# A change to a kernel

A Trainium2 kernel in raw Bass. Each change is traced through the code before it is run; then its result is given, and at the end why.

## The inputs

From the reference program:

~~~python
D_MODEL = 1024
BATCH = 1
SEQ = 128
DEPTH = 1
DEC_BATCH = 1
DEC_SEQ = 2048
PAST_LEN = 128
GRID_W = 64
D_HYENA = 512
D_RET = 512
N_RET_HEADS = 4
RET_HEAD_DIM = D_RET // N_RET_HEADS
RET_CHUNK = 128
SHORT_CONV = 3
FILTER_EMB = 33
FILTER_HIDDEN = 64
N_EXPERTS = 16
EC_CAPACITY_FACTOR = 2
D_EXPERT = 1024
ROPE_BASE = 10000.0
EPS = 1e-6
IN_COLS = 3 * D_HYENA + 4 * D_RET + 2 * D_MODEL
kernel_name = "hybrid_hyena_retention_ec_dit_step"
F32 = jnp.float32
~~~

The reference program's inputs, by name, type and shape:

~~~text
x_prompt: float32 [1, 128, 1024]
x_sample: float32 [1, 2048, 1024]
state_ret_fwd: float32 [1, 1, 4, 128, 128]
state_ret_bwd: float32 [1, 1, 4, 128, 128]
c: float32 [1, 1024]
c_ctx: float32 [1024]
w_mod: float32 [1, 1024, 6144]
b_mod: float32 [1, 6144]
norm1_g: float32 [1, 1024]
w_in: float32 [1, 1024, 5632]
hy_conv_w: float32 [1, 3, 1536]
hy_conv_b: float32 [1, 1536]
hy_f_w1: float32 [1, 33, 64]
hy_f_b1: float32 [1, 64]
hy_f_freq: float32 [1, 64]
hy_f_w2: float32 [1, 64, 64]
hy_f_b2: float32 [1, 64]
hy_f_w3: float32 [1, 64, 1024]
hy_decay: float32 [1, 1024]
hy_bias: float32 [1, 512]
ret_decay_fwd: float32 [1, 4]
ret_decay_bwd: float32 [1, 4]
ret_gn_g: float32 [1, 512]
w_hy_o: float32 [1, 512, 1024]
w_ret_o: float32 [1, 512, 1024]
w_out: float32 [1, 1024, 1024]
norm2_g: float32 [1, 1024]
w_router: float32 [1, 1024, 16]
w_e_gate: float32 [1, 16, 1024, 1024]
w_e_up: float32 [1, 16, 1024, 1024]
w_e_down: float32 [1, 16, 1024, 1024]
norm_f_g: float32 [1024]
~~~

## The kernel

This version passes the check below. Parts that the changes do not touch are left out, as marked.

~~~python
import numpy as np
import concourse.bass as bass
from concourse import mybir
from contextlib import ExitStack
F32 = mybir.dt.float32
I32 = mybir.dt.int32
BF16 = mybir.dt.bfloat16
F32R = mybir.dt.float32r
ALU = mybir.AluOpType
ACT = mybir.ActivationFunctionType
AX = mybir.AxisListType
P = 128
DM = 1024
KT = DM // P
LAT, CTX = 2048, 128
NLAT = LAT // P
NT = NLAT + 1
TOK = LAT + CTX
DH = 512
CB = DH // P
HEADS, HD = 4, 128
# ... lines 22 to 29 left out
        self.sem = sem
# ... lines 31 to 34 left out
    def at(self, rnd, step):
        return (rnd + 2) * self.k + self.steps.index(step) + 1
# ... lines 37 to 55 left out
    sb = lambda n, sh, dt=F32: ctx.enter_context(nc.sbuf_tensor(f"{phase}_{n}", sh, dt))
    pb = lambda n, sh: ctx.enter_context(nc.psum_tensor(f"{phase}_{n}", sh, F32))
    def sem(n):
        s["own"].append(s["stack"].enter_context(nc.semaphore(f"{phase}_{n}")))
        return s["own"][-1]
# ... lines 61 to 64 left out
        for sem in each if isinstance(each, list) else [each]:
            sp.sem_inc(sem, HAD)
def retire(sp, s):
    for sem in s["last"]:
        sp.sem_clear(sem)
def take(v, k):
    return bass.ds(v, k)
def constants():
# ... lines 73 to 102 left out
    for p in range(PAIRS):
        for b in range(2):
            kk = 2 * p + b
            ph = -2 * np.pi * (n2[:, None] * (kk + 0.5) / 4096 + n2[:, None] * k2[None, :] / N2)
            cs, sn = np.cos(ph), np.sin(ph)
# ... lines 108 to 149 left out
def phase_filters(nc, d, s):
# ... lines 151 to 156 left out
    with ExitStack() as ctx:
        sb, pb, sem, counted = makers(nc, ctx, s, "filters")
        wm = sb("wm", [P, WB, KT, 512])
        cond = sb("cond", [P, KT, 2])
# ... lines 161 to 164 left out
        parts = sb("parts", [P, 2, 512])
# ... lines 166 to 172 left out
        dec = sb("dec", [P, 4, DH])
# ... lines 174 to 196 left out
        PM, AM = counted("pe_mod", ["parts"]), counted("act_mod", ["parts"])
# ... lines 198 to 204 left out
        with nc.Block() as block:
            @block.sync
            def _(sp):
# ... lines 208 to 214 left out
                sp.dma_start(cond[:], d["cond"]).then_inc(ls, 16)
                sp.dma_start(sel[:], d["sel"]).then_inc(lc, 16)
                def chunk(t):
                    if t >= WB:
                        sp.wait_ge(PM.sem, PM.at(t - WB, "parts"))
# ... lines 220 to 225 left out
                for n in range(2):
                    for h in range(2):
                        sp.dma_start(dec[64 * h:64 * h + 64, 3 * n, :], d["decay"][h ^ n:(h ^ n) + 1, :].partition_broadcast(64))\
                          .then_inc(ld, 16)
                    sp.dma_start(dec[:, n + 1, :], d["decay"][n:n + 1, :].partition_broadcast(P)).then_inc(ld, 16)
# ... lines 231 to 235 left out
                for p in range(NP):
                    if p in PARTS and PARTS[p] + WB < CH:
                        chunk(PARTS[p] + WB)
                    if p % 2 == 1:
# ... lines 240 to 245 stand in the diff
                sp.dma_start(d["cspec"].rearrange("a p c -> p a c"), cspec[:]).then_inc(outs, 16)
                for h in range(2):
                    sp.wait_ge(kst[h], 16 * 4 + HAD)
# ... lines 249 to 251 left out
            def _(pe):
                for steps in (PL, PM, PR, PT, PS):
# ... lines 254 to 261 left out
                def mod_parts(t):
                    pe.wait_ge(wld[t % WB], 16 * (t // WB + 1))
                    pe.wait_ge(AM.sem, AM.at(t - 1, "parts"))
# ... lines 265 to 267 left out
                    mm.then_inc(*PM.inc("parts"))
                def mod_row(t):
                    pe.wait_ge(AM.sem, AM.at(t, "parts"))
                    pe.wait_ge(AR.sem, AR.at(t - 1, "row"))
                    pe.matmul(pmt[0:2, :], sel[:], parts[:, t % 2, :], start=True, stop=True).then_inc(*PR.inc("row"))
# ... lines 273 to 336 left out
            def _(act):
# ... lines 338 to 341 left out
                act.activation(scond[:, :, 0:2], cond[:], ACT.Silu).then_inc(silu, 1)
                act.wait_ge(bar, 4)
                def argument(n):
# ... lines 345 to 347 left out
                    act.activation(arg[:, at:at + m], pa[:, b, 0:m], ACT.Identity,
                                   bias=fb[:, n // 5:n // 5 + 1], scale=fcol[:, 1:2]).then_inc(*AL.inc(f"a{n}"))
# ... lines 350 to 354 left out
                def envelope(t):
# ... lines 356 to 358 left out
                    act.activation(env[:, t % 4, :], dec[:, which, :], ACT.Exp, scale=negt[:, t:t + 1]).then_inc(*AE.inc("env"))
                def spectrum(t):
                    act.wait_ge(PS.sem, PS.at(t, "spec"))
                    if t < N2:
                        act.wait_ge(kst[t // 4 % 2], 16 * (t // 8) + HAD)
                        act.activation(spec[:, t // 4 % 2, t % 4, :], ps[:, t % 2, :], ACT.Copy).then_inc(*AS.inc("spec"))
                    else:
                        act.activation(cspec[:, t - N2, :], ps[:, t % 2, :], ACT.Copy).then_inc(*AS.inc("spec"))
                def mod_parts(t):
                    act.wait_ge(PM.sem, PM.at(t, "parts"))
                    act.wait_ge(PR.sem, PR.at(t - 2, "row"))
                    act.activation(parts[:, t % 2, :], pm, ACT.Copy).then_inc(*AM.inc("parts"))
                def mod_row(t):
                    act.wait_ge(PR.sem, PR.at(t, "row"))
                    act.activation(mrow[:, 512 * t:512 * t + 512], pmt[0:2, :], ACT.Copy).then_inc(*AR.inc("row"))
# ... lines 374 to 412 left out
            def _(v):
# ... lines 414 to 420 left out
                def reduced(n):
# ... lines 422 to 424 left out
                    v.tensor_scalar(r, a, float(1 / (2 * np.pi)), ROUND, ALU.mult, ALU.add).then_inc(*VL.inc(f"r{n}"))
# ... lines 426 to 450 left out
                v.scalar_tensor_tensor(dec[:], dec[:], -1.0, dec[:], ALU.mult, ALU.max).then_inc(bar, 1)
# ... lines 452 to 476 left out
def layout(x):
# ... lines 478 to 487 left out
    o["w_qkvg"] = c(w[:, :, 1536:3584].reshape(KT, P, 4, 512).transpose(2, 1, 0, 3))
# ... lines 489 to 497 left out
    o["state_f"] = c(x["state_ret_fwd"][0, 0].transpose(1, 0, 2).reshape(P, 512))
# ... lines 499 to 505 left out
    gate, up = (x[n][0].reshape(NE, KT, P, KT, P).transpose(0, 3, 2, 1, 4).reshape(NE, KT, P, DM)
                for n in ("w_e_gate", "w_e_up"))
# ... lines 508 to 523 stand in the diff
    v.wait_ge(done_a, 1)
    v.tensor_scalar(w, y, 1.0, None, ALU.add).then_inc(done_v, 1)
    v.wait_ge(done_a, 2)
# ... lines 527 to 537 left out
    v.scalar_tensor_tensor(lg[:], raw[:], 0.0, e, ALU.min, ALU.subtract).then_inc(done_v, 1)
def log_decays_scalar(act, tmp, done_a, done_v):
    a, y, w, r = (tmp[:, n, :] for n in range(4))
    act.wait_ge(done_v, 1)
    act.activation(y, a, ACT.Exp, scale=-1.0).then_inc(done_a, 1)
    act.wait_ge(done_v, 2)
    act.activation(r, w, ACT.Ln).then_inc(done_a, 1)
# ... lines 545 to 553 stand in the diff
        xn = sb("xn", [P, DM])
# ... lines 555 to 572 stand in the diff
        expo = sb("expo", [P, 2])
        zeta = sb("zeta", [P, 8])
        dec = sb("dec", [P, 8])
# ... lines 576 to 588 stand in the diff
        sst = [sem(f"st_state{h}") for h in range(2)]
        kst = [sem(f"st_kvb{h}") for h in range(2)]
        fin = sem("st_final")
        ca, cv, cs = sem("decay_act"), sem("decay_dve"), sem("consts")
        AF = counted("act_front", ["square", "sqrt", "xn"] + [f"h{k}" for k in range(KT // 2)] + ["high"])
        VF = counted("dve_front", ["rstd"] + [f"h{k}" for k in range(KT // 2, KT)] + ["low"])
        PF = counted("pe_front", ["xT"])
        PB = counted("pe_back", ["q", "k", "v", "g", "qkT", "kvf", "kvb"])
        AB = counted("act_back", ["v", "silu", "qT", "kT", "kvb"])
        VB = counted("dve_back", ["qc", "qs1", "qs2", "q", "kc", "ks1", "ks2", "k",
                                         "s0", "s1", "s2", "s3"])
        GB = counted("pool_back", ["vzf", "vzb", "gs"])
        LOOP = NLAT - 2
        with nc.Block() as block:
            @block.sync
            def _(sp):
                had(sp, hst, qst, vst, kst, sst)
# ... lines 606 to 612 stand in the diff
                def load_rope(t, h):
                    sp.wait_ge(VB.sem, VB.at(t - 2, "k"))
                    sp.dma_start(rope[:, h].rearrange("p a b -> p (a b)"), d["rope"][take(t, 1)])\
                      .then_inc(rld[h], 16)
                def stores(t, h, more):
                    context = isinstance(t, int) and t == NLAT
                    sp.wait_ge(AF.sem, AF.at(t, "h3"))
                    sp.wait_ge(VF.sem, VF.at(t, "h7"))
                    sp.dma_start(d["hT"][:, :, take(t * P, P)], hT[:]).then_inc(hst, 16)
                    if more:
                        load_x(t + 2, h)
                    if not context:
                        sp.wait_ge(VB.sem, VB.at(t - 1, "s3"))
                        sp.dma_start(d["state"][take(t, 1)], state[:, h, :]).then_inc(sst[h], 16)
                    if more:
                        load_rope(t + 2, h)
                    sp.wait_ge(AB.sem, AB.at(t, "v"))
                    sp.dma_start(d["v"][take(t, 1)], vs[:, h, :]).then_inc(vst[h], 16)
                    sp.wait_ge(GB.sem, GB.at(t, "gs"))
                    sp.dma_start(d["gs"][take(t, 1)], gs[:, h, :]).then_inc(vst[h], 16)
                    sp.wait_ge(AB.sem, AB.at(t, "kT"))
                    sp.dma_start(d["qkT"][take(t, 1)], qkT[:, h].rearrange("p a b -> p (a b)")).then_inc(qst[h], 16)
                    sp.wait_ge(AB.sem, AB.at(t, "kvb"))
                    if context:
                        sp.dma_start(d["new_b"].rearrange("e p c -> p e c"),
                                     kvb[:, h, :].rearrange("p (e c) -> p e c", e=HEADS)).then_inc(kst[h], 16)
                        sp.wait_ge(VB.sem, VB.at(t, "s3"))
                        sp.dma_start(d["new_f"].rearrange("e p c -> p e c"),
# ... lines 641 to 656 stand in the diff
                for t in range(LOOP, NT):
                    stores(t, t % 2, t + 2 < NT)
                for h in range(2):
# ... lines 660 to 663 left out
                    sp.wait_ge(sst[h], 16 * (NLAT // 2) + HAD)
# ... lines 665 to 668 left out
            def _(pe):
                PF.give(pe)
                PB.give(pe)
                def front(t, h):
                    pe.wait_ge(AF.sem, AF.at(t, "xn"))
                    pe.wait_ge(AF.sem, AF.at(t - 1, "h3"))
                    pe.wait_ge(VF.sem, VF.at(t - 1, "h7"))
                    for k in range(KT):
                        mm = pe.transpose(tp[:, P * k:P * k + P], xn[:, P * k:P * k + P], s["ident"][:])
                    mm.then_inc(*PF.inc("xT"))
                def project(t, h, n, name):
                    pe.wait_ge(w_dve, 4 * n + 4)
# ... lines 681 to 684 left out
                def back_1(t, h):
                    pe.wait_ge(AF.sem, AF.at(t, "high"))
                    pe.wait_ge(VF.sem, VF.at(t, "low"))
                    pe.wait_ge(VB.sem, VB.at(t - 1, "q"))
                    project(t, h, 0, "q")
                    pe.wait_ge(VB.sem, VB.at(t - 1, "k"))
                    project(t, h, 1, "k")
                def back_2(t, h):
                    pe.wait_ge(VB.sem, VB.at(t - 1, "s3"))
                    project(t, h, 2, "v")
                    pe.wait_ge(AB.sem, AB.at(t - 1, "kvb"))
# ... lines 696 to 701 left out
                    mm.then_inc(*PB.inc("qkT"))
                    for n, name in enumerate(("kvf", "kvb")):
                        pe.wait_ge(GB.sem, GB.at(t, ("vzf", "vzb")[n]))
                        pe.wait_ge(AB.sem, AB.at(t, ("v", "silu")[n]))
                        for e in range(HEADS):
                            mm = pe.matmul(pq[2 + n][:, P * e:P * e + P], qk[:, 1, P * e:P * e + P],
                                           vz[:, n, P * e:P * e + P], start=True, stop=True)
                        mm.then_inc(*PB.inc(name))
                front(0, 0)
                with pe.Fori(0, LOOP // 2, 1) as i:
                    for h in range(2):
                        back_1(i * 2 + h, h)
                        front(i * 2 + (h + 1), 1 - h)
                        back_2(i * 2 + h, h)
                for t in range(LOOP, NT):
                    back_1(t, t % 2)
                    if t + 1 < NT:
                        front(t + 1, (t + 1) % 2)
                    back_2(t, t % 2)
            @block.scalar
# ... lines 722 to 735 stand in the diff
                    act.activation(xn[:], x[:, h, :], ACT.Square, scale=DM ** -0.5, accum_out=ssq[:, h:h + 1])\
# ... lines 737 to 744 stand in the diff
                    for m in range(KT // 2):
                        act.activation(hT[:, m, :], tp[:, P * m:P * m + P], ACT.Identity,
                                       bias=s["shift1"][:, m, cond:cond + 1], scale=s["scale1"][:, m, cond:cond + 1])\
                           .then_inc(*AF.inc(f"h{m}"))
                    act.wait_ge(AF.sem, AF.at(t, "h3"))
                    act.wait_ge(VF.sem, VF.at(t, "h7"))
# ... lines 751 to 756 stand in the diff
                    act.wait_ge(GB.sem, GB.at(t - 2, "vzb"))
                    act.activation(vs[:, h, :], pq[2][:], ACT.Copy).then_inc(*AB.inc("v"))
                    act.wait_ge(PB.sem, PB.at(t, "g"))
                    act.activation(gs[:, h, :], pq[3][:], ACT.Silu).then_inc(*AB.inc("silu"))
                    act.wait_ge(PB.sem, PB.at(t, "qkT"))
                    act.wait_ge(qst[h], 16 * k + HAD)
                    for n, name in enumerate(("qT", "kT")):
                        act.activation(qkT[:, h, n, :], qt[n][:], ACT.Copy).then_inc(*AB.inc(name))
# ... lines 765 to 776 stand in the diff
                    back_1(i * 2 + 1, 1, i)
                for t in range(LOOP, NT):
                    if t + 1 < NT:
                        front(t + 1, (t + 1) % 2, int(t + 1 == NT - 1), (t + 1) // 2)
                    back_1(t, t % 2, t // 2)
            @block.vector
            def _(v):
# ... lines 784 to 805 stand in the diff
                def turn(t, h, k, n, name):
                    v.wait_ge(PB.sem, PB.at(t, name))
                    if n == 0:
                        v.wait_ge(rld[h], 16 * (k + 1))
                    v.wait_ge(PB.sem, PB.at(t - 1, "kvb" if n else "qkT"))
                    v.wait_ge(VB.sem, VB.at(t, "q") if n else VB.at(t - 1, "k"))
                    heads = lambda a: a.rearrange("p (e c) -> p e c", e=HEADS)
                    v.tensor_tensor(heads(cosm[:]), heads(pq[n][:]),
                                    rope[:, h, 2 * n, :].unsqueeze(1).broadcast_to([P, HEADS, P]), ALU.mult)\
                     .then_inc(*VB.inc(name + "c"))
                    part = lambda a: a.rearrange("p (e g u c) -> p e g u c", e=HEADS, g=2, u=2)
                    sin = rope[:, h, 2 * n + 1, :].rearrange("p (g u c) -> p g u c", g=2, u=2)
# ... lines 818 to 822 left out
                    v.tensor_tensor(qk[:, n, :], cosm[:], sinm[:], ALU.add).then_inc(*VB.inc(name))
                def back_1(t, h, k):
                    turn(t, h, k, 0, "q")
                    turn(t, h, k, 1, "k")
# ... lines 827 to 832 stand in the diff
                        cut = slice(P * e, P * e + P)
                        if context:
                            v.tensor_copy(kvf[:, cut], pq[2][:, cut]).then_inc(*VB.inc(f"s{e}"))
                        else:
                            v.wait_ge(VB.sem, VB.at(t - 1, f"s{e}"))
# ... lines 838 to 866 stand in the diff
                    for n, name in enumerate(("vzf", "vzb")):
                        g.tensor_tensor(vz[:, n, :].rearrange("p (e c) -> p e c", e=HEADS),
                                        vs[:, h, :].rearrange("p (e c) -> p e c", e=HEADS),
                                        zeta[:, 4 * n:4 * n + 4].unsqueeze(2).broadcast_to([P, HEADS, P]), ALU.mult)\
                         .then_inc(*GB.inc(name))
                    g.wait_ge(AB.sem, AB.at(t, "silu"))
                    g.tensor_tensor(gs[:, h, :], gs[:, h, :], gn[:], ALU.mult).then_inc(*GB.inc("gs"))
                with g.Fori(0, NLAT // 2, 1) as i:
                    for h in range(2):
                        back(i * 2 + h, h, i)
                back(NLAT, 0, NLAT // 2)
# ... lines 878 to 882 left out
def phase_hyena_in(nc, d, s):
    GR = N2 // 4
    NB = len(COLUMNS)
    with ExitStack() as ctx:
        sb, pb, sem, counted = makers(nc, ctx, s, "hyin")
        hh = sb("hT_high", [P, KT, TOK], F32R)
        hl = sb("hT_low", [P, KT, TOK], F32R)
        raw = sb("w_hy", [P, KT, P])
        wh = sb("w_high", [P, 2, KT, P], F32R)
        wl = sb("w_low", [P, 2, KT, P], F32R)
# ... lines 893 to 900 left out
        HALF = KT // 2
        staged = [c[:, 0, :], c[:, 1, :], z[:], u[:]]
        PIECES = [(b, HALF * g) for b in range(NB) for g in range(2)]
# ... lines 904 to 915 left out
        ldc = sem("ld_hyc")
# ... lines 917 to 934 left out
        with nc.Block() as block:
            @block.sync
            def _(sp):
                had(sp, xst, cst, ust)
                sp.dma_start(conv[:], d["conv"].rearrange("i p z k -> p i z k")).then_inc(ldc, 16)
                sp.dma_start(f1[:], d["f1u"]).then_inc(ldc, 16)
                def weights(i, m):
                    sp.wait_ge(VW.sem, VW.at(i, f"w{m - 1}") if m else VW.at(i - 1, "w2"))
                    sp.dma_start(raw[:], d["w_hy"][i, :, m]).then_inc(wld, 16)
# ... lines 944 to 975 left out
            def _(pe):
                for steps in (PZ, PT, PS):
                    steps.give(pe)
                pe.wait_ge(ldc, 32)
# ... lines 980 to 1027 left out
            def _(act):
# ... lines 1029 to 1031 left out
                def split(i, m):
                    slot = (3 * i + m) % 2
                    act.wait_ge(wld, i * 48 + 16 * (m + 1))
                    act.wait_ge(PZ.sem, PZ.at(i, "z04") if m == 2 else PZ.at(i - 1, zs[m + 1][4]))
                    act.activation(wh[:, slot].rearrange("p a b -> p (a b)"), raw[:].rearrange("p a b -> p (a b)"),
                                   ACT.Copy).then_inc(*AW.inc(f"w{m}"))
# ... lines 1038 to 1083 left out
            def _(v):
# ... lines 1085 to 1087 left out
                def split(i, m):
                    slot = (3 * i + m) % 2
                    v.wait_ge(AW.sem, AW.at(i, f"w{m}"))
                    flat = lambda a: a.rearrange("p a b -> p (a b)")
                    v.tensor_tensor(flat(wl[:, slot]), flat(raw[:]), flat(wh[:, slot]).bitcast(F32), ALU.subtract)\
                     .then_inc(*VW.inc(f"w{m}"))
                def turned(i, g):
                    if g == GR:
                        v.wait_ge(PT.sem, PT.at(i, "TC"))
                        v.wait_ge(cst, 16 * i + HAD)
                        v.tensor_copy(uc[:], pt[:, 0, 0:P]).then_inc(*VT.inc("TC"))
                        return
                    v.wait_ge(PT.sem, PT.at(i, f"T{g}"))
                    v.wait_ge(PS.sem, PS.at(i, f"S{g - 2}") if g >= 2 else PS.at(i - 1, f"S{g + GR - 2}"))
                    v.tensor_copy(ut[:, g % 2, :], pt[:, g % 2, 0:256]).then_inc(*VT.inc(f"T{g}"))
# ... lines 1103 to 1144 left out
def phase_middle(nc, d, s):
    SL = 4
# ... lines 1147 to 1151 left out
    with ExitStack() as ctx:
        sb, pb, sem, counted = makers(nc, ctx, s, "middle")
# ... lines 1154 to 1171 left out
        qkT = sb("qkT5", [P, SL, 2, 512])
        vv = sb("v5", [P, SL, 512])
        gs = sb("gs5", [P, SL, 512])
        sf = sb("sf5", [P, SL, 512])
        kvb = sb("kvb5", [P, SL, 512])
# ... lines 1177 to 1182 left out
        dec = sb("dec5", [P, 8])
# ... lines 1184 to 1191 left out
        lg = s["lg"]
# ... lines 1193 to 1195 left out
        py, pcr, pcy = bank[:, 0:4, :], bank[:, 0:2, :], bank[:, 4, :]
# ... lines 1197 to 1209 left out
        ldc = sem("ld_c5")
        ld = [sem(f"ld_chunk{m}") for m in range(SL)]
        st = [sem(f"st_yret{h}") for h in range(2)]
        ca, cv, cs = sem("decay_act5"), sem("decay_dve5"), sem("consts5")
# ... lines 1214 to 1223 left out
        with nc.Block() as block:
# ... lines 1225 to 1305 left out
                def front(t):
                    m = t % SL
                    pe.wait_ge(ldp[m], 48 * (t // SL + 1))
                    for b in range(2):
                        rows = slice(64 * b, 64 * b + 64)
                        pe.wait_ge(AS.sem, AS.at(t - 1, f"k{b}"))
                        mm = pe.matmul(pk[:, b, :], tg[rows, m, P:2 * P], ks[rows, m, :], start=True, stop=True)
                    mm.then_inc(*PS.inc("k"))
                    for b in range(2):
                        rows = slice(64 * b, 64 * b + 64)
                        pe.wait_ge(VS.sem, VS.at(t - 1, f"a{b}"))
                        mm = pe.matmul(pu[:, b, :], tg[rows, m, 0:P], us[rows, m, :], start=True, stop=True)
                    mm.then_inc(*PS.inc("u"))
# ... lines 1319 to 1407 left out
            def _(act):
                for steps in (AS, AB, AD, AY):
                    steps.give(act)
                def front(t):
                    act.wait_ge(PS.sem, PS.at(t, "k"))
                    for b in range(2):
                        act.wait_ge(VS.sem, VS.at(t - 2, f"a{b}"))
                        act.activation(kk[:, t % 2, b, :], pk[:, b, :], ACT.Copy).then_inc(*AS.inc(f"k{b}"))
# ... lines 1416 to 1436 left out
                for n in range(2):
                    for e in range(HEADS):
                        act.activation(xi[:, n, e, :], dist[:, 2 + n, :], ACT.Exp,
                                       scale=lg[:, 4 * n + e:4 * n + e + 1]).then_inc(cs, 1)
# ... lines 1441 to 1456 left out
            def _(v):
# ... lines 1458 to 1480 left out
                def norm(r):
                    m, h = r % SL, r % 2
                    v.wait_ge(AD.sem, AD.at(r, "std"))
                    v.reciprocal(rstd[:, h, :], rstd[:, h, :]).then_inc(*VB.inc("rstd"))
                    v.wait_ge(VB.sem, VB.at(r, "rstd"))
                    v.wait_ge(PY.sem, PY.at(r - 2, "yT"))
                    for e in range(HEADS):
                        cut = slice(P * e, P * e + P)
                        v.tensor_scalar(on[:, h, cut], pO[:, cut], mv[:, h, e, 0:1], rstd[:, h, e:e + 1],
                                        ALU.subtract, ALU.mult).then_inc(*VB.inc(f"n{e}"))
                    v.wait_ge(VB.sem, VB.at(r, "n3"))
                    v.tensor_tensor(y[:, h, :], on[:, h, :], gs[:, m, :], ALU.mult).then_inc(*VB.inc("y"))
# ... lines 1493 to 1548 left out
            def _(g):
# ... lines 1550 to 1553 left out
                def front(r):
                    m, h = r % SL, r % 2
                    g.wait_ge(ld[m], 80 * (r // SL) + (48 if r == NLAT else 80))
                    g.wait_ge(PO.sem, PO.at(r - 2, "o"))
                    for n, name in enumerate(("qf", "qb")):
                        g.tensor_tensor(qx[:, h, n, :], qkT[:, m, 0, :], xi[:, n].rearrange("p e c -> p (e c)"),
                                        ALU.mult).then_inc(*GF.inc(name))
                def state(r):
# ... lines 1562 to 1575 left out
def phase_merge(nc, d, s):
    HC = KT // 2
    NB, BW = len(BLOCKS), BLOCKS[0][1]
    ROUNDS = 2 * NB
    with ExitStack() as ctx:
        sb, pb, sem, counted = makers(nc, ctx, s, "merge")
        raw = sb("w_gates", [P, 2, KT, P])
        wh = sb("w_gates_high", [P, HC, 2, KT, P], F32R)
        wl = sb("w_gates_low", [P, HC, 2, KT, P], F32R)
# ... lines 1585 to 1597 left out
        py = pb("py6", [P, 2, 2, 512])
# ... lines 1599 to 1613 left out
        with nc.Block() as block:
# ... lines 1615 to 1775 left out
            def _(v):
# ... lines 1777 to 1788 left out
                def split_gates(c, j):
                    flat = lambda a: a.rearrange("p a b -> p (a b)")
# ... lines 1791 to 1793 left out
                def split_projections(c):
                    flat = lambda a: a.rearrange("p a b c -> p (a b c)")
# ... lines 1796 to 1847 left out
ROW = DM + NE
def phase_out(nc, d, s):
    LOOP = NLAT - 2
    with ExitStack() as ctx:
        sb, pb, sem, counted = makers(nc, ctx, s, "out")
        wh = sb("w_out_high", [P, KT, DM], F32R)
        wl = sb("w_out_low", [P, KT, DM], F32R)
# ... lines 1855 to 1857 left out
        scale = sb("scale2", [P, 2, DM])
# ... lines 1859 to 1876 left out
        ldw = sem("ld_w6")
        PIECES = [(512 * j, k) for j in range(2) for k in range(0, KT, 2)]
        wld = [sem(f"ld_wout{j}") for j in range(len(PIECES))]
        w_act, w_dve = sem("w_high_ready"), sem("w_split")
# ... lines 1881 to 1884 left out
        cv = sem("consts6")
# ... lines 1886 to 1893 left out
        with nc.Block() as block:
            @block.sync
            def _(sp):
                had(sp, xst, rst)
                def load(t, h, at):
                    sp.wait_ge(VF.sem, VF.at(t - 2, "low"))
                    sp.dma_start(mT[:, h], d["merged"][:, :, take(at, P)]).then_inc(mld[h], 16)
                def load_x(t, h, k):
                    sp.wait_ge(VB.sem, VB.at(t - 2, "h2a"))
                    sp.wait_ge(xst[h], 16 * k + HAD)
                    sp.dma_start(x[:, h, :], d["xs"][take(t, 1)]).then_inc(ld[h], 16)
# ... lines 1905 to 1946 left out
                def front(t, h, k):
                    pe.wait_ge(AF.sem, AF.at(t, "high"))
                    pe.wait_ge(VF.sem, VF.at(t, "low"))
                    pe.wait_ge(VA.sem, VA.at(t - 2, "t1"))
                    for j in range(2):
                        cols = slice(512 * j, 512 * j + 512)
                        for q in range(KT):
                            if q % 2 == 0:
                                pe.wait_ge(w_dve, 4 * j + q // 2 + 1)
                            mm = product(pe, po[:, h, cols], (mh[:, h, q, :], ml[:, h, q, :]), (wh[:, q, cols], wl[:, q, cols]),
                                         q == 0, q == KT - 1)
                    mm.then_inc(*PF.inc("o"))
# ... lines 1959 to 1988 left out
            def _(act):
# ... lines 1990 to 1993 left out
                def front(t, h, k):
                    act.wait_ge(mld[h], 16 * (k + 1))
                    act.wait_ge(PF.sem, PF.at(t - 2, "o"))
                    act.activation(mh[:, h].rearrange("p a b -> p (a b)"),
                                   mT[:, h].rearrange("p a b -> p (a b)"), ACT.Copy).then_inc(*AF.inc("high"))
                def norm(t, h):
                    act.wait_ge(VA.sem, VA.at(t, "x"))
                    act.activation(junk[:], x[:, h, :], ACT.Square, scale=DM ** -0.5, accum_out=ssq[:, h:h + 1])\
                       .then_inc(*AB.inc("sq"))
                    act.wait_ge(AB.sem, AB.at(t, "sq"))
                    act.activation(ssq[:, h:h + 1], ssq[:, h:h + 1], ACT.Sqrt, bias=eps[:]).then_inc(*AB.inc("std"))
                def turned(t, h):
                    act.wait_ge(PB.sem, PB.at(t, "hT"))
                    act.wait_ge(PR.sem, PR.at(t - 2, "r"))
                    act.activation(hT[:, h, 0:4].rearrange("p a b -> p (a b)"), tp[:, 0:512], ACT.Copy)\
                       .then_inc(*AB.inc("hT"))
# ... lines 2010 to 2035 left out
            def _(v):
# ... lines 2037 to 2039 left out
                def front(t, h):
                    v.wait_ge(AF.sem, AF.at(t, "high"))
                    v.tensor_tensor(ml[:, h].rearrange("p a b -> p (a b)"), mT[:, h].rearrange("p a b -> p (a b)"), mh[:, h].rearrange("p a b -> p (a b)").bitcast(F32),
                                    ALU.subtract).then_inc(*VF.inc("low"))
# ... lines 2044 to 2061 left out
                def norm(t, h, k, n):
                    v.wait_ge(AB.sem, AB.at(t, "std"))
                    v.reciprocal(ssq[:, h:h + 1], ssq[:, h:h + 1]).then_inc(*VB.inc("rstd"))
                    if slot(t, h) < 2:
                        v.wait_ge(rst[h], 16 * k + HAD)
                    v.wait_ge(VB.sem, VB.at(t, "rstd"))
                    v.scalar_tensor_tensor(row[:, slot(t, h), 0:DM], x[:, h, :], ssq[:, h:h + 1], scale[:, n, :],
                                           ALU.mult, ALU.mult).then_inc(*VB.inc("h2a"))
                    v.wait_ge(VB.sem, VB.at(t, "h2a"))
                    v.tensor_tensor(row[:, slot(t, h), 0:DM], row[:, slot(t, h), 0:DM], shift[:, n, :], ALU.add).then_inc(*VB.inc("h2"))
                def turned(t, h):
                    v.wait_ge(PB.sem, PB.at(t, "hT"))
                    v.wait_ge(PR.sem, PR.at(t - 2, "r"))
                    v.tensor_copy(hT[:, h, 4:8].rearrange("p a b -> p (a b)"), tp[:, 512:DM]).then_inc(*VB.inc("hT"))
# ... lines 2076 to 2117 left out
RINGS = {"gu": 4, "d": 4}
STAGES = {"gu": 4, "d": KT}
# ... lines 2120 to 2125 left out
def phase_experts(nc, d, s):
    DIGITS = 15
    with ExitStack() as ctx:
        sb, pb, sem, counted = makers(nc, ctx, s, "experts")
        raw = {kind: sb(f"w_raw_{kind}", [P, STAGES[kind], DM]) for kind in STAGES}
        wh = {kind: sb(f"w_high_{kind}", [P, RINGS[kind], DM], F32R) for kind in RINGS}
        wl = {kind: sb(f"w_low_{kind}", [P, RINGS[kind], DM], F32R) for kind in RINGS}
# ... lines 2133 to 2153 left out
        xs = sb("xg", [P, 3, ROW])
# ... lines 2155 to 2179 left out
        ldc, ldb, lds = sem("ld_c9"), sem("ld_band"), sem("ld_seg")
        rld = {kind: [sem(f"ld_raw_{kind}{j}") for j in range(STAGES[kind])] for kind in STAGES}
# ... lines 2182 to 2208 left out
        SPOTS = 12
        SPOT = [*range(9), *range(5), *range(9, 12)]
        ldf = sem("ld_final")
        xld = [sem(f"ld_xacc{m}") for m in range(SPOTS)]
# ... lines 2213 to 2236 left out
        with nc.Block() as block:
# ... lines 2238 to 2261 left out
            def _(pe):
# ... lines 2263 to 2300 left out
                def column(e, h, f, name, to):
                    w = place(f"{name}{f}")[1] % RINGS["gu"]
                    high, low = wh["gu"], wl["gu"]
# ... lines 2304 to 2309 left out
                def down(e, f):
                    w, j = f % RINGS["d"], f % 2
                    high, low = wh["d"], wl["d"]
# ... lines 2313 to 2361 left out
            def _(act):
# ... lines 2363 to 2366 left out
                def split(e, at):
                    name = STREAM[at]
                    kind, n = place(name)
                    r = n % STAGES[kind]
                    act.wait_ge(rld[kind][r], e * (16 * COUNT[kind] // STAGES[kind]) + 16 * (n // STAGES[kind] + 1))
                    act.wait_ge(PW.sem, PW.at(*back(e, kind, n - RINGS[kind])))
                    act.activation(wh[kind][:, n % RINGS[kind], :], raw[kind][:, r, :], ACT.Copy).then_inc(*AW.inc(name))
# ... lines 2374 to 2378 left out
                def turned(e, h, q, src):
                    act.wait_ge(PX.sem, PX.at(e, f"x{q}"))
                    act.activation(xh[:, h, q, :], src[:, 0:SLOTS], ACT.Copy).then_inc(*AX.inc(f"x{q}"))
# ... lines 2382 to 2440 left out
            def _(v):
# ... lines 2442 to 2466 left out
                parts = lambda a, n: a[:, 0:2, :] if n == 0 else a[:, 2, :]
# ... lines 2468 to 2504 left out
                flat = lambda a, n: a[:].rearrange("p a b -> p (a b)")[:, 0:256] if n == 0 else a[:, 2, :]
# ... lines 2506 to 2548 left out
                def split(e, at):
                    name = STREAM[at]
                    kind, n = place(name)
                    w = n % RINGS[kind]
                    v.wait_ge(AW.sem, AW.at(e, name))
                    v.tensor_tensor(wl[kind][:, w, :], raw[kind][:, n % STAGES[kind], :], wh[kind][:, w, :].bitcast(F32),
                                    ALU.subtract).then_inc(*VW.inc(name))
                def turned(e, h, q, src):
                    v.wait_ge(AX.sem, AX.at(e, f"x{q}"))
                    v.tensor_tensor(xl[:, h, q, :], src[:, 0:SLOTS], xh[:, h, q, :].bitcast(F32), ALU.subtract)\
                     .then_inc(*VX.inc(f"x{q}"))
# ... lines 2560 to 2743 left out
def kernel(**inputs):
# ... lines 2745 to 2755 left out
    state = (1, 1, HEADS, HD, HD)
    return (r["out_y_prompt"].reshape(1, CTX, DM), r["out_y_sample"].reshape(1, LAT, DM),
            r["out_new_f"].reshape(state), r["out_new_b"].reshape(state))
~~~

## The check

Each version is built for the chip and then run in the instruction-level simulator with its race detector on. The run must end, and the outputs must be finite and agree with the reference within bounds. A version can fail by a data race, a semaphore race, a deadlock, NaN or inf, wrong values, a read of memory that it has not written, or a refusal by the build. The simulator fills memory that was never written with NaN and refuses most reads of bytes that still belong to an earlier tile. The race detector takes semaphore waits and drains, with what follows from them, as order. Queue order serves between TensorE's matmuls and transposes, except in the row-tile case below; on another engine it does not order a compute instruction's write after an earlier compute instruction's read, whatever the distance. It also counts as data races, when nothing orders them, two engines on one PSUM bank and 32-partition quadrant, reads included; two matmuls from different row tiles of one tiling mode into one bank and quadrant; and two Pool instructions in which different Q7 cores both read or both write the same 16 partitions, the cores being counted from each operand's start partition. A wait on an engine's compute instruction covers its earlier compute instructions. Most reads of SBUF or PSUM bytes last written under another tensor's name are refused, padding included.

## Change 1, to the kernel above

~~~diff
--- before.py
+++ after.py
@@ -240,6 +240,17 @@
                         t = 2 * p + 1
                         sp.wait_ge(AS.sem, AS.at(t, "spec"))
                         sp.dma_start(d["kspec"][:, t - 3:t + 1, :], spec[:, t // 4 % 2]).then_inc(kst[t // 4 % 2], 16)
+                    if p in (7, 9):
+                        sp.wait_ge(PM.sem, PM.at(9 if p == 7 else 10, "parts"))
+                        for m in range(4 * (p == 9), 4 + 4 * (p == 9)):
+                            n, k = PIECES[m]
+                            sp.dma_start(s["w_early"][:, m].rearrange("p (a b) -> p a b", b=512), d["w_qkvg"][n, :, k:k + 2, :])\
+                              .then_inc(s["ld_w_early"][m], 16)
+                    if p == 11:
+                        sp.wait_ge(PM.sem, PM.at(11, "parts"))
+                        for h in range(2):
+                            sp.dma_start(s["x_early"][:, h, :], d["xs"][take(h, 1)]).then_inc(s["ld_x_early"][h], 16)
+                            sp.dma_start(s["rope_early"][:, h, :], d["rope"][take(h, 1)]).then_inc(s["ld_rope_early"][h], 16)
                 sp.wait_ge(GR.sem, GR.at(CH - 1, "row"))
                 sp.dma_start(d["mod"], mrow[:]).then_inc(outs, 16)
                 sp.wait_ge(AS.sem, AS.at(N2 + 1, "spec"))
@@ -508,16 +519,28 @@
     rows = {"g": gate, "u": up, "d": x["w_e_down"][0].reshape(NE, KT, P, DM)}
     o["w_stream"] = c(np.stack([rows[n[0]][:, int(n[1])] for n in STREAM], 1).reshape(NE * NS, P, DM))
     return o
+EARLY = 8
+TILE_WORDS = 17 * 512
+PIECES = [(n, k) for n in range(4) for k in range(0, KT, 2)]
 def persistent(nc, ctx):
     sb = lambda n, sh, dt=F32: ctx.enter_context(nc.sbuf_tensor(n, sh, dt))
-    return {
+    sem = lambda n: ctx.enter_context(nc.semaphore(n))
+    s = {
         "own": [], "last": [], "stack": ExitStack(), "last_stack": ExitStack(),
         "ident": sb("ident", [P, P]),
         "lg": sb("log_decays", [P, 8]),
         "scale1": sb("scale1", [P, KT, 2]),
         "shift1": sb("shift1", [P, KT, 2]),
         "aff": sb("aff", [P, NT, NE]),
+        "ld_w_early": [sem(f"ld_w_early{m}") for m in range(EARLY)],
+        "ld_x_early": [sem(f"ld_x_early{h}") for h in range(2)],
+        "ld_rope_early": [sem(f"ld_rope_early{h}") for h in range(2)],
     }
+    base = nc.sbuf_base
+    s["w_early"] = nc.alloc_sbuf_tensor_at("w_early", [P, EARLY, 1024], F32, offset=base)
+    s["x_early"] = nc.alloc_sbuf_tensor_at("x_early", [P, 2, DM], F32, offset=base + 4 * TILE_WORDS)
+    s["rope_early"] = nc.alloc_sbuf_tensor_at("rope_early", [P, 2, 512], F32, offset=base + 4 * (TILE_WORDS + 2 * DM))
+    return s
 def log_decays_vector(v, lg, raw, tmp, done_a, done_v):
     a, y, w, r, e = (tmp[:, n, :] for n in range(5))
     v.scalar_tensor_tensor(a, raw[:], -1.0, raw[:], ALU.mult, ALU.max).then_inc(done_v, 1)
@@ -545,9 +568,19 @@
 def phase_tokens(nc, d, s):
     with ExitStack() as ctx:
         sb, pb, sem, counted = makers(nc, ctx, s, "tokens")
+        qkT = sb("qkT", [P, 2, 2, 512])
+        vs = sb("vs", [P, 2, 512])
+        vz = sb("vz", [P, 2, 512])
+        gs = sb("gs", [P, 2, 512])
+        kvb = sb("kvb", [P, 2, 512])
+        state = sb("state", [P, 2, 512])
+        kvf = sb("kvf", [P, 512])
+        qk = sb("qk", [P, 2, 512])
+        sb("early", [P, 2 * DM + 1024])
+        x = s["x_early"]
+        rope = s["rope_early"][:].rearrange("p a (b c) -> p a b c", b=4)
         wh = sb("w_high", [P, 4, KT, 512], F32R)
         wl = sb("w_low", [P, 4, KT, 512], F32R)
-        x = sb("x", [P, 2, DM])
         ssq = sb("ssq", [P, 2])
         rstd = sb("rstd", [P, 2])
         eps = sb("eps", [P, 1])
@@ -555,18 +588,9 @@
         hT = sb("hT", [P, KT, P])
         hh = sb("h_high", [P, 2, KT, P], F32R)
         hl = sb("h_low", [P, 2, KT, P], F32R)
-        rope = sb("rope", [P, 2, 4, P])
         cosm = sb("cosm", [P, 512])
-        qk = sb("qk", [P, 2, 512])
         sinm = sb("sinm", [P, 512])
-        qkT = sb("qkT", [P, 2, 2, 512])
-        vs = sb("vs", [P, 2, 512])
-        vz = sb("vz", [P, 2, 512])
-        gs = sb("gs", [P, 2, 512])
         gn = sb("gn", [P, 512])
-        state = sb("state", [P, 2, 512])
-        kvb = sb("kvb", [P, 2, 512])
-        kvf = sb("kvf", [P, 512])
         raw = sb("raw", [P, 8])
         lg = s["lg"]
         tmp = sb("tmp", [P, 5, 8])
@@ -576,13 +600,10 @@
         tp = pb("tp", [P, KT * P])
         pq = [pb(f"p{n}", [P, 512]) for n in "qkvg"]
         qt = [pb(f"pt{n}", [P, 512]) for n in "qk"]
-        ldw, ldc = [sem(f"ld_w{n}") for n in range(3)], sem("ld_c")
+        ldc, lds = sem("ld_c"), sem("ld_state")
+        early, ldw = s["w_early"], s["ld_w_early"]
         w_act, w_dve = sem("w_high_ready"), sem("w_split")
-        staged = [qkT[:, 0].rearrange("p a b -> p (a b)"), qkT[:, 1].rearrange("p a b -> p (a b)"),
-                  kvb[:].rearrange("p a b -> p (a b)")]
-        PIECES = [(n, k) for n in range(4) for k in range(0, KT, 2)]
-        xld = [sem(f"ld_x{h}") for h in range(2)]
-        rld = [sem(f"ld_rope{h}") for h in range(2)]
+        xld, rld = s["ld_x_early"], s["ld_rope_early"]
         hst = sem("st_h")
         qst = [sem(f"st_qk{h}") for h in range(2)]
         vst = [sem(f"st_v{h}") for h in range(2)]
@@ -606,7 +627,6 @@
                 sp.dma_start(raw[:], d["ret_decay"].partition_broadcast(P)).then_inc(ldc, 16)
                 sp.dma_start(expo[:], d["expo"]).then_inc(ldc, 16)
                 sp.dma_start(gn[:], d["ret_gn_g"].partition_broadcast(P)).then_inc(ldc, 16)
-                sp.dma_start(state[:, 0, :], d["state_f"]).then_inc(ldc, 16)
                 def load_x(t, h):
                     sp.wait_ge(AF.sem, AF.at(t - 2, "xn"))
                     sp.dma_start(x[:, h, :], d["xs"][take(t, 1)]).then_inc(xld[h], 16)
@@ -641,16 +661,15 @@
                                      kvf[:].rearrange("p (e c) -> p e c", e=HEADS)).then_inc(fin, 16)
                     else:
                         sp.dma_start(d["kvb"][take(t, 1)], kvb[:, h, :]).then_inc(kst[h], 16)
-                load_x(0, 0)
-                load_x(1, 1)
-                load_rope(0, 0)
-                load_rope(1, 1)
-                for m, (n, k) in enumerate(PIECES):
-                    if m >= 3:
-                        sp.wait_ge(w_dve, m - 2)
-                    sp.dma_start(staged[m % 3].rearrange("p (a b) -> p a b", b=512), d["w_qkvg"][n, :, k:k + 2, :])\
-                      .then_inc(ldw[m % 3], 16)
-                sp.wait_ge(ldc, 64)
+                for m in range(EARLY, len(PIECES)):
+                    n, k = PIECES[m]
+                    sp.wait_ge(w_dve, m - EARLY + 1)
+                    sp.dma_start(early[:, m % EARLY].rearrange("p (a b) -> p a b", b=512), d["w_qkvg"][n, :, k:k + 2, :])\
+                      .then_inc(ldw[m % EARLY], 16)
+                sp.wait_ge(w_dve, len(PIECES))
+                sp.dma_start(state[:, 0, :], d["state_f"]).then_inc(lds, 16)
+                sp.wait_ge(ldc, 48)
+                sp.wait_ge(lds, 16)
                 with sp.Fori(0, LOOP // 2, 1) as i:
                     for h in range(2):
                         stores(i * 2 + h, h, True)
@@ -722,14 +741,20 @@
             def _(act):
                 AF.give(act)
                 AB.give(act)
-                log_decays_scalar(act, tmp, ca, cv)
-                act.wait_ge(cv, 9)
-                for n in range(2):
-                    act.activation(zeta[:, 4 * n:4 * n + 4], lg[:, 4 * n:4 * n + 4], ACT.Exp, scale=expo[:, n:n + 1])\
-                       .then_inc(cs, 1)
-                act.activation(dec[:], lg[:], ACT.Exp, scale=float(P)).then_inc(cs, 1)
-                act.wait_ge(cs, 4)
-                def front(t, h, cond, k):
+                act.wait_ge(cs, 1)
+                def decays():
+                    log_decays_scalar(act, tmp, ca, cv)
+                    act.wait_ge(cv, 9)
+                    for n in range(2):
+                        act.activation(zeta[:, 4 * n:4 * n + 4], lg[:, 4 * n:4 * n + 4], ACT.Exp, scale=expo[:, n:n + 1])\
+                           .then_inc(cs, 1)
+                    act.activation(dec[:], lg[:], ACT.Exp, scale=float(P)).then_inc(cs, 1)
+                def split(m):
+                    n, k = PIECES[m]
+                    act.wait_ge(ldw[m % EARLY], 16 * (m // EARLY + 1))
+                    act.activation(wh[:, n, k:k + 2].rearrange("p a b -> p (a b)"), early[:, m % EARLY], ACT.Copy)\
+                       .then_inc(w_act, 1)
+                def norm(t, h, k):
                     act.wait_ge(xld[h], 16 * (k + 1))
                     act.wait_ge(PF.sem, PF.at(t - 1, "xT"))
                     act.wait_ge(AF.sem, AF.at(t - 1, "xn"))
@@ -737,8 +762,10 @@
                        .then_inc(*AF.inc("square"))
                     act.wait_ge(AF.sem, AF.at(t, "square"))
                     act.activation(rstd[:, h:h + 1], ssq[:, h:h + 1], ACT.Sqrt, bias=eps[:]).then_inc(*AF.inc("sqrt"))
+                def scale(t, h):
                     act.wait_ge(VF.sem, VF.at(t, "rstd"))
                     act.activation(xn[:], x[:, h, :], ACT.Copy, scale=rstd[:, h:h + 1]).then_inc(*AF.inc("xn"))
+                def turned(t, h, cond):
                     act.wait_ge(PF.sem, PF.at(t, "xT"))
                     act.wait_ge(hst, 16 * t + HAD)
                     act.wait_ge(VF.sem, VF.at(t - 1, "low"))
@@ -751,6 +778,10 @@
                     act.wait_ge(PB.sem, PB.at(t - 2, "g"))
                     act.activation(hh[:, h].rearrange("p a b -> p (a b)"), hT[:].rearrange("p a b -> p (a b)"),
                                    ACT.Copy).then_inc(*AF.inc("high"))
+                def front(t, h, cond, k):
+                    norm(t, h, k)
+                    scale(t, h)
+                    turned(t, h, cond)
                 def back_1(t, h, k):
                     act.wait_ge(PB.sem, PB.at(t, "v"))
                     act.wait_ge(vst[h], 32 * k + HAD)
@@ -765,12 +796,25 @@
                     act.wait_ge(PB.sem, PB.at(t, "kvb"))
                     act.wait_ge(kst[h], 16 * k + HAD)
                     act.activation(kvb[:, h, :], pq[3][:], ACT.Copy).then_inc(*AB.inc("kvb"))
-                front(0, 0, 0, 0)
-                for m, (n, k) in enumerate(PIECES):
-                    act.wait_ge(ldw[m % 3], 16 * (m // 3 + 1))
-                    act.activation(wh[:, n, k:k + 2].rearrange("p a b -> p (a b)"), staged[m % 3], ACT.Copy)\
-                       .then_inc(w_act, 1)
-                with act.Fori(0, LOOP // 2, 1) as i:
+                norm(0, 0, 0)
+                split(0)
+                scale(0, 0)
+                split(1)
+                split(2)
+                turned(0, 0, 0)
+                for m in range(3, EARLY):
+                    split(m)
+                norm(1, 1, 0)
+                scale(1, 1)
+                for m in range(EARLY, len(PIECES)):
+                    split(m)
+                decays()
+                turned(1, 1, 0)
+                act.wait_ge(w_dve, len(PIECES))
+                back_1(0, 0, 0)
+                front(2, 0, 0, 1)
+                back_1(1, 1, 0)
+                with act.Fori(1, LOOP // 2, 1) as i:
                     front(i * 2 + 1, 1, 0, i)
                     back_1(i * 2, 0, i)
                     front(i * 2 + 2, 0, 0, i + 1)
@@ -784,22 +828,28 @@
                 VF.give(v)
                 VB.give(v)
                 v.memset(eps[:], EPS).then_inc(cs, 1)
-                v.wait_ge(ldc, 64)
-                log_decays_vector(v, lg, raw, tmp, ca, cv)
-                v.wait_ge(cs, 4)
-                def front(t, h, cond, k):
+                def split(m):
+                    n, k = PIECES[m]
+                    v.wait_ge(w_act, m + 1)
+                    flat = lambda a: a[:, n, k:k + 2].rearrange("p a b -> p (a b)")
+                    v.tensor_tensor(flat(wl), early[:, m % EARLY], flat(wh).bitcast(F32), ALU.subtract).then_inc(w_dve, 1)
+                def turned(t, h, cond):
                     v.wait_ge(PF.sem, PF.at(t, "xT"))
                     v.wait_ge(hst, 16 * t + HAD)
                     v.wait_ge(AF.sem, AF.at(t - 1, "high"))
                     for m in range(KT // 2, KT):
                         v.tensor_scalar(hT[:, m, :], tp[:, P * m:P * m + P], s["scale1"][:, m, cond:cond + 1],
                                         s["shift1"][:, m, cond:cond + 1], ALU.mult, ALU.add).then_inc(*VF.inc(f"h{m}"))
+                def low(t, h):
                     v.wait_ge(AF.sem, AF.at(t, "high"))
                     v.wait_ge(VF.sem, VF.at(t, "h7"))
                     v.wait_ge(PB.sem, PB.at(t - 2, "g"))
                     v.tensor_tensor(hl[:, h].rearrange("p a b -> p (a b)"), hT[:].rearrange("p a b -> p (a b)"),
                                     hh[:, h].rearrange("p a b -> p (a b)").bitcast(F32), ALU.subtract)\
                      .then_inc(*VF.inc("low"))
+                def front(t, h, cond):
+                    turned(t, h, cond)
+                    low(t, h)
                 def norm(t, h):
                     v.wait_ge(AF.sem, AF.at(t, "sqrt"))
                     v.reciprocal(rstd[:, h:h + 1], rstd[:, h:h + 1]).then_inc(*VF.inc("rstd"))
@@ -827,6 +877,8 @@
                 def back_2(t, h, k):
                     v.wait_ge(PB.sem, PB.at(t, "kvf"))
                     context = isinstance(t, int) and t == NLAT
+                    if isinstance(t, int) and t == 0:
+                        v.wait_ge(lds, 16)
                     if not context:
                         v.wait_ge(sst[1 - h], 16 * (k + h) + HAD)
                     for e in range(HEADS):
@@ -838,29 +890,44 @@
                             v.scalar_tensor_tensor(state[:, 1 - h, cut], state[:, h, cut], dec[:, e:e + 1],
                                                    pq[2][:, cut], ALU.mult, ALU.add).then_inc(*VB.inc(f"s{e}"))
                 norm(0, 0)
-                front(0, 0, 0, 0)
-                for m, (n, k) in enumerate(PIECES):
-                    v.wait_ge(w_act, m + 1)
-                    flat = lambda a: a[:, n, k:k + 2].rearrange("p a b -> p (a b)")
-                    v.tensor_tensor(flat(wl), staged[m % 3], flat(wh).bitcast(F32), ALU.subtract).then_inc(w_dve, 1)
-                with v.Fori(0, LOOP // 2, 1) as i:
+                split(0)
+                split(1)
+                turned(0, 0, 0)
+                split(2)
+                low(0, 0)
+                for m in range(3, EARLY):
+                    split(m)
+                norm(1, 1)
+                for m in range(EARLY, len(PIECES)):
+                    split(m)
+                v.wait_ge(ldc, 48)
+                log_decays_vector(v, lg, raw, tmp, ca, cv)
+                v.wait_ge(cs, 4)
+                back_1(0, 0, 0)
+                front(1, 1, 0)
+                back_2(0, 0, 0)
+                norm(2, 0)
+                back_1(1, 1, 0)
+                front(2, 0, 0)
+                back_2(1, 1, 0)
+                with v.Fori(1, LOOP // 2, 1) as i:
                     for h in range(2):
                         norm(i * 2 + (h + 1), 1 - h)
                         back_1(i * 2 + h, h, i)
-                        front(i * 2 + (h + 1), 1 - h, 0, i + h)
+                        front(i * 2 + (h + 1), 1 - h, 0)
                         back_2(i * 2 + h, h, i)
                 for t in range(LOOP, NT):
                     if t + 1 < NT:
                         norm(t + 1, (t + 1) % 2)
                     back_1(t, t % 2, t // 2)
                     if t + 1 < NT:
-                        front(t + 1, (t + 1) % 2, int(t + 1 == NLAT), (t + 1) // 2)
+                        front(t + 1, (t + 1) % 2, int(t + 1 == NLAT))
                     back_2(t, t % 2, t // 2)
             @block.gpsimd
             def _(g):
                 GB.give(g)
                 g.wait_ge(cs, 4)
-                g.wait_ge(ldc, 64)
+                g.wait_ge(ldc, 48)
                 def back(t, h, k):
                     g.wait_ge(AB.sem, AB.at(t, "v"))
                     g.wait_ge(PB.sem, PB.at(t - 1, "kvb"))
~~~

### Trace

1. The diff, hunk by hunk.
- Filters, SP queue: at `p == 7` and `p == 9` loads weight pieces 0-3 and 4-7 into `w_early` on `ld_w_early[m]`; at `p == 11` loads `x_early` and `rope_early`. The waits are on `PM` "parts" of trips 9, 10, 11.
- `persistent`: adds `EARLY`, `TILE_WORDS`, a global `PIECES`, twelve semaphores, and three tensors placed at `nc.sbuf_base`.
- Tokens allocations: eight tiles move to the front, a placeholder `early` follows, `x` and `rope` become views of the early tensors.
- Old allocations and `staged` are removed; `lds` is new; `ldw`, `xld`, `rld` become the persistent semaphores.
- SP: the `state_f` load moves behind `w_dve >= 16`; pieces 8-15 reload `early`; `ldc` target becomes 48.
- ACT, DVE: `front` is split, the first loop trip is peeled, decays move later.
- Pool: `ldc` target 48.

2. Addresses in words from `base`, taking allocation in order from `sbuf_base` (the allocator itself is not printed).
- `w_early`: 0 to 8192. `x_early`: 8704 to 10752. `rope_early`: 10752 to 11776.
- Tokens: `qkT` 0-2048, `vs` 2048-3072, `vz` 3072-4096, `gs` 4096-5120, `kvb` 5120-6144, `state` 6144-7168, `kvf` 7168-7680, `qk` 7680-8704. The total 8704 equals `17 * 512`, and the 3072-word placeholder covers `x_early` and `rope_early` exactly.
- Slots of `early`: 0,1 lie on `qkT`, 2 on `vs`, 3 on `vz`, 4 on `gs`, 5 on `kvb`, 6 on `state`, 7 on `kvf` and `qk[:, 0, :]` (7168-8192).
- Tokens space is unchanged: the 3072 words of `x` and `rope` became the placeholder.

3. Filters phase. `wm` is `[P, WB, KT, 512]`, the first allocation, 4096 words a slot. Pieces 0-3 land on slot 0, pieces 4-7 on slot 1, `x_early` and `rope_early` in slot 2. Do the waits free those slots? With `WB = 3` and twelve chunks, the last chunks of slots 0, 1, 2 are 9, 10, 11, which are the trips waited on through `PM.at(9 ...)`, `10`, `11`. `WB`, `CH` and `PARTS` are left out, so this fit and the absence of a cycle cannot be confirmed from print.

4. Name `PIECES`. The filters function now reads the global. `phase_hyena_in` and `phase_out` assign their own local `PIECES`, which shadow it only there. `d["w_qkvg"][n, :, k:k + 2, :]` is 128 x 2 x 512 and matches `w_early[:, m]` with `b=512`.

5. Load counts. `ldw[j]` reaches 16 in filters and 32 after piece `j + 8`. `split(m)` waits `16 * (m // 8 + 1)`: 16 for m = 0-7, 32 for m = 8-15. The reload of slot j waits `w_dve >= j + 1`, and DVE split j waited `w_act >= j + 1`, so both readers are done. `xld[h]` holds 16 from filters; `norm(0,0,0)` and `norm(1,1,0)` wait 16, `front(2,0,0,1)` waits 32, met by `load_x(2, 0)` in `stores(0)`. `rld` follows the same count. `ldc` has three DMAs left, 48. Whether `AF.at(-2, "xn")` style initial counts change is moot: no step list changed.

6. Deadlock in the prologue? ACT `scale(0)` needs DVE `norm(0)`, which is first on DVE. DVE `turned(0)` needs PE `xT(0)`, after `xn(0)`. ACT "high"(0) needs `h7`, issued after DVE split 1, which needs ACT split 1, already issued. ACT `scale(1)` needs DVE `norm(1)`, after DVE split 7. ACT `norm(1)` waits `xT(0)` before overwriting `xn`. `decays()` pairs with `log_decays_vector` after both engines' split 15. ACT `turned(1)` needs `xT(1)`: PE runs `back_1(0)` (needs `w_dve` 4 and 8, "high"(0), "low"(0)), then `front(1)`. It needs `hst >= 16 + HAD`: SP reaches `stores(0)` after `w_dve >= 16` and `lds`. It then waits `VF h7(1)`: DVE does `back_1(0)` (needs only PE q, k and `rld`) and then `front(1)`. No cycle forms. The `cs` count is still 1 + 3 = 4; `eps` is covered by `act.wait_ge(cs, 1)`.

7. Peeled trip against the loop. ACT i = 0 was `front(1)`, `back_1(0,0,0)`, `front(2,0,0,1)`, `back_1(1,1,0)`; the peeled code issues the same in the same step order. DVE i = 0 was norm(1), back_1(0), front(1), back_2(0), norm(2), back_1(1), front(2), back_2(1); it matches. Loops from i = 1 to 6 cover t = 2 to 13, and the tail t = 14 to 16 is unchanged.

8. First writes over each `early` slot, against the reload DMA and the ACT and DVE reads.
- `qkT`, `vs`, `gs`, `kvb` by ACT in `back_1(0)`: behind `act.wait_ge(w_dve, len(PIECES))`, which covers all DVE splits, and through `w_act` ACT's own reads.
- `vz` by Pool: waits `AB "v"(0)`, which follows that same wait.
- `state[:, 0]` by DMA: behind `sp.wait_ge(w_dve, len(PIECES))`. DVE reads it behind `v.wait_ge(lds, 16)`, SP stores it behind `sp.wait_ge(lds, 16)`. `state[:, 1]` is written by DVE after that `lds` wait, which carries the order.
- `kvf` is written only at t = 16.
- `qk[:, 0, :]` remains, taken next.

9. `qk[:, 0, :]` (7680-8192) is written by DVE in `turn(0, q)`; DVE split 15 reads `early[:, 7]` (7168-8192) on the same engine. Queue order does not order this write after the read, and the PE wait gives only `w_dve >= 4`. Is there another chain? Between them DVE runs `log_decays_vector` and `v.wait_ge(cs, 4)`. Its first instruction, issued after split 15, increments `cv`. ACT waits `cv >= 1`, later `cv >= 9`, and then increments `cs` to 4; DVE also waits `ca >= 1`. A wait on an engine's compute instruction covers its earlier compute instructions, so split 15 precedes ACT's increments, which precede DVE's later writes. ACT's read of slot 7 and the reload DMA precede split 15 through `w_act >= 16`. The chain closes the hazard.

10. Reads under names. `early`, `x`, `rope` are written by DMA under the same early names they are read by. Each aliased tile is written under its own name before its read: `qk` n = 0 and 1 before PE use, `state[:, 0]` by its load. The placeholder is never read. `dec` and `zeta` are read after `cs >= 4` on DVE and Pool; `lg` after `cv >= 9`.

11. PSUM `tp`: ACT reads columns 0-511 (one bank), DVE 512-1023 (the other). PE `front(1)` waits `h3(0)` and `h7(0)` before rewriting both. `ssq` and `rstd` use column 1 for t = 1, apart from column 0.

12. Weighing. Counts match, no cycle appears, and every overwrite of an `early` slot has a wait. The riskiest new access is the DVE write of `qk[:, 0, :]` over slot 7, closed by `v.wait_ge(cs, 4)` through `cv`. What stays open rests on unprinted lines: `WB`, the builder's handling of `alloc_sbuf_tensor_at`, and whether DMAs left in flight across the phase boundary are accepted. The forecast is a pass.

Verdict before the run: it passes the check (chance of passing: 66 in 100).

### Result

The version passed the check. It also gave the right result on a Trainium2 chip.

## Why change 1 passed

A near version read memory that it had not written, or went out of bounds:

~~~text
RuntimeError: Attempt to read data for sbuf tensor tokens_x (id: 49) accessed memory that's potentially conflicting with
  - x_early_50 (line 541, 
~~~

From that version to this one:

~~~diff
--- before.py
+++ after.py
@@ -577,6 +577,7 @@
         kvf = sb("kvf", [P, 512])
         qk = sb("qk", [P, 2, 512])
-        x = sb("x", [P, 2, DM])
-        rope = sb("rope", [P, 2, 4, P])
+        sb("early", [P, 2 * DM + 1024])
+        x = s["x_early"]
+        rope = s["rope_early"][:].rearrange("p a (b c) -> p a b c", b=4)
         wh = sb("w_high", [P, 4, KT, 512], F32R)
         wl = sb("w_low", [P, 4, KT, 512], F32R)
~~~

The most fragile place is the first read of the prefetched token tiles. At `p == 11` the filters phase writes them by DMA as `s["x_early"][:, h, :]` and `s["rope_early"][:, h, :]`. The removed `load_x(0, 0)` and `load_x(1, 1)` were the writes that preceded the first reads of `x`.

The deciding rule comes from the check and the message, not from the Trainium skill: most reads of bytes last written under another tensor's name are refused. `x = s["x_early"]` and the `rope_early` view make the reader's name the writer's name. `sb("early", [P, 2 * DM + 1024])` only reserves those 3072 words behind the eight tiles, which total 8704 = `17 * 512` words.

The near version allocated `x = sb("x", [P, 2, DM])` at that spot. The message names the pair: a read of `tokens_x` conflicts with `x_early_50`. The read is likely the Square of `x[:, h, :]` in `norm(0, 0, 0)`. In the original kernel the same `sb("x", ...)` was safe because `load_x` wrote it under that name first. The near version on a chip is not run; the addresses likely coincide.

The tiles over `w_early` are written under their own names before they are read. `act.wait_ge(w_dve, len(PIECES))`, the same wait on SP, and `v.wait_ge(cs, 4)` order those writes.

The trace in hindsight. Step 10 decided it: `x` and `rope` are read under the names they were written by. Step 12 ranked the `qk[:, 0, :]` write as riskiest; the near version broke on the naming instead.

Step 6 is false in "needs only PE q, k and `rld`": `turn` also waits on `PB.at(t - 1, "kvb" if n else "qkT")` and `VB.at(t, "q") if n else VB.at(t - 1, "k")`. No cycle follows. Step 8 is imprecise in "by ACT in `back_1(0)`": that call writes only the h = 0 halves, and slot 1, which is `qkT[:, 1]`, is first written in `back_1(1, 1, 0)`, behind the same `w_dve` wait.

Step 2 assumed allocation order from `sbuf_base`; step 3 guessed `WB = 3` and twelve chunks from left-out lines. The pass settles that the filters waits suffice, that `alloc_sbuf_tensor_at` aliasing builds, and that the early loads crossing the phase boundary are accepted.

To carry over. When a load moves into an earlier phase through a tensor placed at a fixed SBUF address, check that the later phase reads those bytes through that same tensor, not through a new allocation at the same address. For each tile that overlays it, check for a write under its own name behind a wait on the last reader.
